# A change to a kernel

A Trainium2 kernel in raw Bass. Each change is traced through the code before it is run; then its result is given, and at the end why.

## The inputs

From the reference program:

~~~python
D_MODEL = 1024
BATCH = 1
SEQ = 256
DEPTH = 2
N_MIXERS = 4
N_HEADS = 8
HEAD_DIM = D_MODEL // N_HEADS
ROPE_THETA = 10000.0
Q_BLOCK = 128
HG_CHUNK = 64
DA_HALF = HEAD_DIM // 2
NSA_GROUPS = 2
NSA_HPG = N_HEADS // NSA_GROUPS
CMP_BLOCK = 32
CMP_STRIDE = 16
SLC_BLOCK = 64
SLC_TOPK = 16
WINDOW = 512
NSA_Q_BLOCK = 64
D_FF = 2816
N_EXPERTS = 8
TOP_K = 2
D_FF_EXPERT = 3584
MOE_BLOCK = 128
LN_EPS = 1e-5
NEG = -1e30
FORCE = 1e9
DEEPNORM_ALPHA = (2 * DEPTH) ** 0.25
DEEPNORM_BETA = (8 * DEPTH) ** -0.25
N_A_LAYERS = DEPTH // 2
N_B_LAYERS = DEPTH - N_A_LAYERS
CONV_WIDTH = 31
N_HEADS_2 = 16
HEAD_DIM_2 = D_MODEL // N_HEADS_2
D_FF_2 = 4 * D_MODEL
D_PLE = 256
EPS = 1e-6
NEG_BIG = -1e30
_drawn_inputs = setup_inputs
def setup_inputs(seed=0):
    out = dict(first_inputs(seed))
    for name, value in second_inputs(seed + 1).items():
        if name != "x":
            out[name + "_2"] = value
    return out
def setup_inputs(seed=0):
    import zlib
    import numpy as np
    out = dict(_drawn_inputs(seed))
    spreads = {}
    factors = {'hg_lb': 8.0,
     'hg_norm_g': 8.0,
     'da_norm_g': 8.0,
     'mix_norm_2': 3.388,
     'conv_b_pw1_2': 8.0,
     'conv_b_dw_2': 4.07,
     'conv_ln_g_2': 3.149,
     'conv_ln_b_2': 8.0,
     'conv_b_pw2_2': 2.697,
     'kv_norm_2': 6.17,
     'ple_norm_2': 8.0}
    for name, (base, spread) in spreads.items():
        noise = np.random.default_rng([zlib.crc32(name.encode()), seed]).standard_normal(out[name].shape)
        drawn = base * np.exp(spread * noise) if base else spread * noise
        out[name] = __import__('jax').numpy.asarray(drawn.astype(out[name].dtype))
    for name, factor in factors.items():
        out[name] = (out[name] * factor).astype(out[name].dtype)
    return out
~~~

## The kernel

This version passes the check below. Parts that the changes do not touch are left out, as marked.

~~~python
import math
from contextlib import ExitStack
import numpy as np
import concourse.bass as bass
from concourse import mybir
P = 128
D = 1024
SEQ = 256
NB = SEQ // P
KT = D // P
NH = 8
DEPTH = 2
W = 512
HALF = W // 2
# ... lines 15 to 34 left out
C_ID, C_AID, C_CAUS = 0, P, 2 * P
# ... lines 36 to 51 left out
def constant_table():
# ... lines 53 to 73 left out
    ang = (np.arange(SEQ, dtype=np.float32)[:, None] * inv[None, :]).astype(np.float32)
# ... lines 75 to 84 left out
class Plan:
# ... lines 86 to 93 left out
    def new_chunks(self, n, loads, half_last=False):
        first = self.chunk
        for c in range(first, first + n):
            for part in range(2):
                if (c, part) != (0, 0):
                    self.loaded[c % RING][part] += loads[c - first] if part == 0 or not half_last or c < first + n - 1 else 0
                    self.part_ready[c, part] = 16 * self.loaded[c % RING][part]
        self.chunk += n
        return first
    def use(self, chunk, part, told=None):
# ... lines 104 to 113 left out
    def use_mlp(self, chunks, down, g0):
        self.sums += NB
        for u in range(len(chunks) + 1):
# ... lines 117 to 119 left out
            if u >= 1:
                for x in down[u - 1]:
                    last = u == len(chunks) and x is down[u - 1][-1]
                    self.use(*x, ("acc", self.sums) if last else None)
# ... lines 124 to 142 left out
def _program(nc, t, ctx):
    def sb(name, shape, dt=F32):
        return ctx.enter_context(nc.sbuf_tensor(name, shape, dt))
    def sem(name):
        return ctx.enter_context(nc.semaphore(name))
    acc = ctx.enter_context(nc.psum_tensor("acc", [P, 4, W], F32))
    up = ctx.enter_context(nc.psum_tensor("up", [P, 2, W], F32))
    tp = ctx.enter_context(nc.psum_tensor("tp", [P, 2, W], F32))
    raw = sb("raw", [P, RAW, CH // 2])
# ... lines 152 to 159 stand in the diff
    half = sb("half", [P, 2, W])
    spare = raw[:, 2 * RING, :]
    wh = sb("wh", [P, SPLITS, CH // 2], F32R)
    wl = sb("wl", [P, SPLITS, CH // 2], F32R)
    hTh = sb("hTh", [P, 2, W], F32R)
    hTl = sb("hTl", [P, 2, W], F32R)
    arena = sb("arena", [P, 5, 2 * D])
    pe_parts = sb("pe_parts", [P, 2, W], F32R)
    vecs = sb("vecs", [P, 10, KT])
    cols, rowcols = vecs[:, 0:7, :], vecs[:, 7:10, :]
    wdw = sb("wdw", [P, KT, CONV])
    wr = sb("wr", [P, KT, NE])
    wf = sb("wf", [P, KT, NH2])
    wrh, wrl = (sb(n, [P, KT, NE], F32R) for n in ("wrh", "wrl"))
    wfh, wfl = (sb(n, [P, KT, NH2], F32R) for n in ("wfh", "wfl"))
    bnd = sb("bnd", [P, 2, 6])
    mv = sb("mv", [P, NB, 2])
    sc = sb("sc", [P, NB, 8])
    ss = sb("ss", [P, NB, NH])
    rs = sb("rs", [P, NB, NH])
    lam = sb("lam", [P, 4 * 64 + 8])
    gn = sb("gn", [P, P])
    att = sb("att", [P, 4, 8])
    few_rows = sb("few_rows", [P, 16 * NB * NE])
    rt = few_rows[:, :].rearrange("p (i b n) -> p i b n", i=16, b=NB)
    ex = lam[:, 0:8 * NE].rearrange("p (i n) -> p i n", i=8)
    slot = sb("slot", [P, NB, NE + MAX_EXTRA])
    gate = sb("gate", [P, NB, NE + MAX_EXTRA])
    extra = sb("extra", [P, 2 + MAX_EXTRA])
    extra_i = sb("extra_i", [P, 3 + MAX_EXTRA], I32)
    gs = lam[:, 260:261]
    fx = few_rows[:, :].rearrange("p (i b n) -> p i b n", i=8, b=NB)
    ncT = sb("ncT", [P, SEQ])
    few = ncT
    bf = sb("bf", [P, NH2])
    ident = cst[:, C_ID:C_ID + P]
# ... lines 196 to 204 left out
    as_cm = lambda a: a.rearrange("p (k n) -> p k n", k=KT)
# ... lines 206 to 208 left out
    lb_rows = arena[0:3 * KT, 0, 0:P]
    lb_cols = arena[:, 0, P:P + 4 * KT].rearrange("p (r k) -> p r k", r=4)
    lb_diag = arena[:, 0, D:2 * D].rearrange("p (k n) -> p k n", k=KT)
    lb_turned = acc[:, 0, 0:3 * KT].rearrange("p (r k) -> p r k", r=3)
# ... lines 213 to 216 left out
    hgS = [a.rearrange("p (s n) -> p s n", s=8)[:, 0:NS] for a in (flat(half[:, :, :]), lf[:, 0, :])]
    hgX = stage[:, 0, 0:P]
    hg_far = stage[:, 1, 0:2 * P].rearrange("p (i n) -> p i n", i=2)
    lev = hTh, hTl
    lfh, lfl = (a[:, :, :].rearrange("p k n -> p (k n)").rearrange("p (b n) -> p b n", b=NB) for a in (xTh, xTl))
# ... lines 222 to 228 left out
    xgh, xgl = xTh[:, :, 0:P], xTl[:, :, 0:P]
    y = as_tm(arena[:, 0, :])
    give_banks = [acc[:, 2, :], acc[:, 3, :], up[:, 0, :], up[:, 1, :]]
    kept = nc.dram_tensor("kept_rows", (SEQ, D), F32, kind="Internal").ap()
# ... lines 233 to 235 left out
    yeh, yel = xTh[:, :, P:2 * P], xTl[:, :, P:2 * P]
    pick = arena[:, 2, 0:2 * P].rearrange("p (b n) -> p b n", b=NB)
    give = arena[:, 2, 2 * P:4 * P].rearrange("p (b n) -> p b n", b=NB)
    pickT = hTl[:, 1, 0:2 * P]
    PADC = CONV - 1
    uT = flat(arena[:, 0:2, :])[:, 0:KT * (SEQ + PADC)].rearrange("p (k n) -> p k n", k=KT)
# ... lines 242 to 249 left out
    vec_rows = arena[0:10 * KT, 2, D:D + P]
    wdw_rows = arena[0:CONV, 0, D:2 * D]
    p_tm = [arena[:, 0, i * W:(i + 1) * W].rearrange("p (b n) -> p b n", b=NB) for i in range(DEPTH)]
    p_T = [half[:, i, :].rearrange("p (k n) -> p k n", k=2) for i in range(DEPTH)]
# ... lines 254 to 257 left out
    xq_first = [as_cm(flat(a[:, :, :])) for a in (hTh, hTl)]
    row_scale = [sc[:, b, 3:4] for b in range(NB)]
    def level_banks(n):
        return acc[:, 0:2, :] if n % 2 == 0 else tp[:, :, :]
# ... lines 262 to 266 left out
    def ring_k(c, n=KT):
# ... lines 268 to 281 left out
    FF_UNITS = D_FF // HALF
# ... lines 283 to 285 left out
    g_ff, t_ff = pl.take_steps([1] * (FF_UNITS * NB))
# ... lines 287 to 320 left out
    after = []
    for i in range(DEPTH):
# ... lines 323 to 337 left out
        d["g_ff"], d["t_ff"] = pl.take_steps([1] * NB + [0] * 14)
        pl.use_mlp([d["c_f"] + 2 * u for u in range(8)],
                   [[(d["c_f"] + 2 * u + 1, x) for x in range(2)] for u in range(8)], d["g_ff"])
        d["a_ff"] = NB * (8 + FF_UNITS + 4) + i * (16 + 2 * NB)
# ... lines 342 to 350 left out
    s_Th = sem("s_Th")
# ... lines 352 to 369 left out
    s_act = sem("s_act")
    s_st = sem("s_st")
    s_T = sem("s_T")
# ... lines 373 to 386 left out
    s_hid_hi, s_hid = sem("hidden_high"), sem("hidden_low")
# ... lines 388 to 412 left out
    told_by = {"used": s_used, "up": s_up, "acc": s_acc}
    def hidden(u, tile, tokens=slice(0, SEQ)):
        if u == 7:
            return [a[:, tile, tokens] for a in (xTh, xTl)]
        at = tile % 2 * SEQ
        return [a[:, tile // 2, at + tokens.start:at + tokens.stop] for a in (hTh, hTl)]
    def hidden_pair(u, x):
# ... lines 420 to 425 stand in the diff
        return ring[:, c % RING, part * (CH // 2):(part + 1) * (CH // 2)]
    block = ctx.enter_context(nc.Block())
    N_HGO, N_LN0, N_LN1, N_DAO, N_LN2 = (NB * i for i in range(5))
    N_CB, N_O, N_FIN = 5 * NB, 6 * NB, 7 * NB
    H_CV, H_F, H_G, H_Q, H_FIN = 0, (1, 4), (2, 5), 3, 6
    A_HG, A_FF, A_DA = 0, NB, 2 * NB
    A_PW2 = 3 * NB
    A_F0, A_O1, A_F1 = 4 * NB, 5 * NB, 6 * NB
    @block.sync
    def _(sp):
# ... lines 436 to 457 left out
        ld(ident, t["consts"][:, C_ID:C_ID + P], s_ident)
# ... lines 459 to 473 left out
        for u in range(FF_UNITS):
# ... lines 475 to 477 left out
            elif u == FF_UNITS - 1:
# ... lines 479 to 491 left out
        def load_half(at, t_, p, w, k, cols_, n, waits=True):
# ... lines 493 to 495 left out
            ld(raw[:, x % RAW, :].rearrange("p (k n) -> p k n", k=n), kp(w[k:k + n * P, cols_]), m_ready[x % RAW])
# ... lines 497 to 503 left out
        def expert(at, e, following):
# ... lines 505 to 507 left out
            for t_ in range(1, EU + 1):
                if t_ < EU:
                    load_gate_up(at, t_, (gate_w, up_w), t_)
                elif following is not None:
# ... lines 512 to 559 left out
    def _(pool):
# ... lines 561 to 571 left out
        with nc.allow_non_contiguous_dma(reason="small parameters"):
# ... lines 573 to 588 left out
            for i, s in enumerate(((t["ln_g"][0, 1], t["ln_b"][0, 1]), (t["ln_g"][1, 0], t["ln_b"][1, 0]),
# ... lines 590 to 594 left out
                if i == 1:
                    pool.wait_ge(at_og, NH * NB)
                    for x, a in enumerate((t["mix_norm_2"][0], t["mix_norm_2"][1], t["kv_norm_2"], t["ffn_norm_2"][0],
                                           t["ffn_norm_2"][1], t["ple_norm_2"][0], t["ple_norm_2"][1], t["conv_b_dw_2"][0],
                                           t["conv_ln_g_2"][0], t["conv_ln_b_2"][0])):
                        pool.dma_start(vec_rows[x * KT:(x + 1) * KT, :], a.rearrange("(k p) -> k p", p=P)).then_inc(s_rowform, 16)
                    pool.dma_start(wdw_rows, t["conv_w_dw_2"][0]).then_inc(s_rowform, 16)
            chain = 0
            def link(ins):
                nonlocal chain
                chain += 1
                ins.then_inc(p_ch, 1)
                pool.wait_ge(p_ch, chain)
# ... lines 608 to 661 left out
    def _(act):
        f = nc.scalar.activation
        chain = 0
        def link(ins):
            nonlocal chain
            chain += 1
            ins.then_inc(a_ch, 1)
            act.wait_ge(a_ch, chain)
        def copy_turn(t_, out, in_):
            act.wait_ge(s_T, t_ + 1)
            f(out, in_, ACT.Copy).then_inc(s_Te, 1)
# ... lines 673 to 678 left out
        def split(n=1):
            nonlocal nsplit
            for _ in range(n):
# ... lines 682 to 685 left out
                if q == 0:
                    act.wait_ge(s_first, 16)
                    f(wh[:, 0, 0:D], raw_half(0)[:, 0:D], ACT.Copy).then_inc(s_qh, 1)
                    act.wait_ge(s_second, 16)
                    f(wh[:, 0, D:2 * D], raw_half(0)[:, D:2 * D], ACT.Copy).then_inc(s_hi, 1)
# ... lines 691 to 697 left out
                f(wh[:, q % SPLITS, :], raw_half(q), ACT.Copy).then_inc(s_hi, 1)
                nsplit += 1
        def turn_hi(tt, out, in_, **kw):
            act.wait_ge(s_T, tt + 1)
            f(out, in_, ACT.Copy, **kw).then_inc(s_Th, 1)
        def to_channels(t0, gain=None, order=BLOCKS, places=range(2 * NB), hi=xTh):
            for x in places:
                b, q = order[x]
                tt = t0 + x
# ... lines 707 to 710 left out
                else:
                    act.wait_ge(s_T, tt + 1)
# ... lines 713 to 715 left out
        def step_copy(tt, dst, chunk, b, nk=4):
            copy_turn(tt, dst[:, nk * chunk:nk * chunk + nk, b * P:(b + 1) * P],
                      tp[:, tt % 2, 0:nk * P].rearrange("p (k n) -> p k n", k=nk))
        def step_copy_halves(tt, chunk, b, scale=1.0):
            act.wait_ge(s_T, tt + 1)
# ... lines 721 to 725 left out
        def step_act(g, out, in_, func, **kw):
            act.wait_ge(s_up, g + 1)
            f(out, in_, func, **kw).then_inc(s_act, 1)
            acts[0] += 1
# ... lines 730 to 743 left out
        def square_rows(stage, b):
# ... lines 745 to 748 left out
            f(squares, h[:, b, :], ACT.Square, accum_out=sc[:, b, 2:3]).then_inc(s_sq, 1)
# ... lines 750 to 752 left out
        def ple_out(n):
            act.wait_ge(s_pp, n + 1)
            f(p_out[:, n % 4 * W:(n % 4 + 1) * W], (acc[:, 0, :], acc[:, 1, :], up[:, 1, :], acc[:, 0, :])[n] if n < 4 else acc[:, n - 4, :],
              ACT.Copy).then_inc(s_ppe, 1)
        def last_squares(c, b):
# ... lines 758 to 760 left out
            f(squares[:, 0:W], h[:, b, c * W:(c + 1) * W], ACT.Square, accum_out=sc[:, b, 4 + c:5 + c]).then_inc(s_sq, 1)
# ... lines 762 to 765 left out
        def rows_from_sums(a0, blocks=range(NB)):
            for b in blocks:
                act.wait_ge(s_acc, a0 + b + 1)
                for q in range(2):
                    f(h[:, b, q * W:(q + 1) * W], acc[:, 2 * b + q, :], ACT.Copy).then_inc(s_h, 1)
# ... lines 771 to 779 left out
        for i, c in enumerate(HG_CHUNKS):
# ... lines 781 to 790 left out
            for b in range(NB):
                g = g_hg + NB * i + b
                func = ACT.Sigmoid if c in (2, 3, 6, 7) else ACT.Silu if c < 2 else ACT.Copy
                if g >= 2:
                    act.wait_ge(s_st, g - 1)
# ... lines 796 to 798 left out
            if i == 6:
                act.wait_ge(s_lbA, 1 + NB)
                f(lf_first[0], lf[:, :, 0:HALF], ACT.Copy).then_inc(hg_fh, 1)
                warm_up(ACT.Exp)
            if c in (2, 3):
                for b in range(NB):
                    act.wait_ge(s_lbD, 2 + (NB * (c - 2) + b) + 1)
                    f(lf[:, b, (c - 2) * W:(c - 1) * W], half[:, (g_hg + b) % 2, :], ACT.Ln).then_inc(s_lbA, 1)
# ... lines 807 to 811 left out
            if i == 3:
                act.wait_ge(s_big, 16)
                for b in range(NB):
                    f(lev[b][:, :, :], big[:, H_LEV + (1 - b) * P:H_LEV + (1 - b) * P + 2 * W].rearrange("p (a n) -> p a n", a=2),
                      ACT.Copy).then_inc(hg_lev, 1)
        act.wait_ge(s_lbA, 1 + 2 * NB)
        act.wait_ge(s_up, g_hg + 8 * NB)
        for n in range(NH * NB + 3):
            if n == 1:
                f(lfh[:, :, HALF:W], lf[:, :, HALF:W], ACT.Copy).then_inc(hg_fh, 1)
            elif 2 <= n < 2 + NB:
                f(lfh[:, n - 2, W:D], lf[:, n - 2, W:D], ACT.Copy).then_inc(hg_fh, 1)
# ... lines 824 to 827 left out
            if 3 <= n < NH * NB + 3:
# ... lines 829 to 831 left out
                if b == 0:
                    f(hgX, hg_cross, ACT.Copy).then_inc(hg_x, 1)
                f(up[:, m % 2, P:2 * P], up[:, m % 2, 0:P], ACT.Square, accum_out=ss[:, b, j:j + 1]).then_inc(hg_sq, 1)
# ... lines 835 to 840 left out
        def mlp(g0, ts, gate, width, down_halves, scale=None, after_turns=None, by_block=False):
            for u in range(len(ts) // NB):
# ... lines 843 to 849 left out
                last = u == len(ts) // NB - 1
# ... lines 851 to 853 left out
                for b in range(NB):
                    tt = ts[NB * u + b]
# ... lines 856 to 862 left out
        for w, w_hi in ((wr, wrh), (wf, wfh)):
            f(w_hi[:, :, :], w[:, :, :], ACT.Copy).then_inc(s_wh, 1)
        mlp(g_ff, t_ff, ACT.Silu, HALF, 1, by_block=True)
# ... lines 866 to 869 left out
        for c in range(6):
# ... lines 871 to 877 left out
            if c == 1:
                act.wait_ge(s_cst, 16)
                for part, src in ((ident_r, ident), (mask_r, causal[:, P:2 * P])):
                    f(part, src, ACT.Copy).then_inc(at_mask, 1)
# ... lines 882 to 891 left out
        for n in range(NA + 3):
            if n < NA:
                exps(n, n % NB, 0, pair_bank(n), 4)
            if 1 <= n <= NA:
# ... lines 896 to 898 left out
                f(half[:, m % 2, 0:w], tp[:, m % 2, 0:w], ACT.Copy).then_inc(at_Te, 1)
# ... lines 900 to 909 left out
        for i in range(DEPTH):
            f(half[:, i, :], up[:, i, :], ACT.Copy).then_inc(s_pTe, 1)
# ... lines 912 to 922 left out
        f(few[0:NE, :], up[0:NE, 0, 0:SEQ], ACT.Copy).then_inc(s_few, 1)
        act.wait_ge(s_turned_in, 1)
        f(vecs[:, :, :], tp[:, 0, 0:10 * KT].rearrange("p (a k) -> p a k", k=KT), ACT.Copy).then_inc(s_vecs, 1)
        f(wdw[:, :, :], tp[:, 1, 0:KT * CONV].rearrange("p (k j) -> p k j", j=CONV), ACT.Copy).then_inc(s_vecs, 1)
# ... lines 927 to 929 left out
        def split_half(at, t_, p):
# ... lines 931 to 938 left out
            f(wh[:, x % SPLITS, :], raw[:, x % RAW, :], ACT.Copy).then_inc(moe["hi"], 1)
        def gathered(at, q):
            act.wait_ge(moe["gath"], at(2, q + 1))
            f(xgh[:, 4 * q:4 * q + 4, :], acc[:, 2 + q, :].rearrange("p (k n) -> p k n", k=4), ACT.Copy).then_inc(moe["xgh"], 1)
        def turned_hidden(at, t_):
            act.wait_ge(moe["T"], at(EU, t_))
            f(hTh[:, 0, :], tp[:, 0, :], ACT.Copy).then_inc(moe["Th"], 1)
        def gate_act(at, t_):
            act.wait_ge(moe["gate"], at(EU, t_ + 1))
            wait_count(act, moe["st"], at(EU, t_))
            f(half[:, 0, :], up[:, 0, :], ACT.Silu).then_inc(moe["act"], 1)
        def expert_out(at):
            act.wait_ge(moe["down"], at(EU, EU))
            f(yeh, acc[:, 0:2, :].rearrange("p a (k n) -> p (a k) n", n=P), ACT.Copy, scale=gs[:, 0:1]).then_inc(moe["yeh"], 1)
        def expert(at, before, following):
            for t_ in range(1, EU + 1):
# ... lines 955 to 967 left out
                if t_ == 3 and before is None:
                    f(y, h[:, :, :], ACT.Copy, scale=ALPHA).then_inc(s_y, 1)
                if t_ == 5:
                    act.wait_ge(moe["turned"], at(1, 1))
                    f(pickT, tp[:, 1, 0:2 * P], ACT.Copy)
                    f(gs[:, :], tp[:, 1, 2 * P:2 * P + 1], ACT.Copy).then_inc(moe["pickT"], 1)
# ... lines 974 to 1020 left out
        def conv_sum(i):
            k = CV_PE[i]
            act.wait_ge(cv_tap, CONV * (i + 1))
            f(cT[:, k, :], acc[:, i, 0:SEQ], ACT.Identity, bias=rowcols[:, 0, k:k + 1]).then_inc(cv_sum, 1)
        def diagonals(xs):
            for x in xs:
# ... lines 1027 to 1030 left out
                f(diag[:, x % DIAGS, :], ident, ACT.Copy, scale=wdw[:, CV_PE[x // CONV], x % CONV:x % CONV + 1]).then_inc(cv_diag, 1)
        for c in range(4):
# ... lines 1033 to 1038 left out
            for b in range(NB):
# ... lines 1040 to 1042 left out
                f(half[:, b, HALF:W], half[:, b, HALF:W], ACT.Sigmoid).then_inc(s_act, 1)
# ... lines 1044 to 1053 left out
        for b in range(NB):
            for q in range(2):
                tt = T_cback + 2 * b + q
                copy_turn(tt, ctm[:, b, q * W:(q + 1) * W], tp[:, tt % 2, :])
        layer_norms()
        for b in range(NB):
            for q in range(2):
                tt = T_cn + 2 * b + q
                act.wait_ge(s_T, tt + 1)
                for k in range(4 * q, 4 * q + 4):
                    kk = slice((k % 4) * P, (k % 4 + 1) * P)
                    ins = f(stage[:, tt % 2, kk], tp[:, tt % 2, kk], ACT.Silu,
                            scale=rowcols[:, 1, k:k + 1], bias=rowcols[:, 2, k:k + 1])
                link(ins)
                f(xTh[:, 4 * q:4 * q + 4, b * P:(b + 1) * P], stage[:, tt % 2, :].rearrange("p (k n) -> p k n", k=4),
                  ACT.Copy).then_inc(s_Th, 1)
        split(2)
        for i, d in enumerate(after):
            if i == 1:
# ... lines 1073 to 1076 left out
                for c in range(4):
                    split()
                    if c == 1:
                        act.wait_ge(f_L, 1)
                        f(few[0:NH2, :], acc[0:NH2, 3, 0:SEQ], ACT.Copy).then_inc(s_few, 1)
                    if 1 <= c <= 2:
                        for b in range(NB):
                            tt = d["t_kv"][NB * (c - 1) + b]
                            act.wait_ge(s_T, tt + 1)
                            for z in kz:
                                ins = f(z[:, 4 * (c - 1):4 * c, b * P:(b + 1) * P],
                                        tp[:, tt % 2, :].rearrange("p (k n) -> p k n", k=4), ACT.Copy)
# ... lines 1089 to 1099 left out
                f(ncT[0:NH2, :], acc[0:NH2, 1, 0:SEQ], ACT.Copy, scale=-1.0).then_inc(f_ct, 1)
# ... lines 1101 to 1114 left out
                for n in range(NA + 2):
                    if n < NA:
                        exps(n, n % NB, NA, at_s[:, n % 2], 2)
                    if 1 <= n <= NA:
# ... lines 1119 to 1121 left out
                        f(half[:, m % 2, 0:w], tp[:, m % 2, 0:w], ACT.Copy).then_inc(at_Te, 1)
# ... lines 1123 to 1127 left out
                rows_from_sums(A_O1, [1])
            else:
                to_channels(d["T_f"], 3, places=BLOCK[0])
                split(1)
            to_channels(d["T_f"], 3 + i, places=BLOCK[1])
            split(1)
            hidden_freed = lambda u, x: pl.told[pl.halves.index((d["c_f"] + 2 * (u - 1) + 1, 1 if u == 1 else x))]
# ... lines 1135 to 1149 stand in the diff
                step_act(d["g_ff"] + b, half[:, b, :], up[:, b, :], ACT.Relu)
# ... lines 1151 to 1157 stand in the diff
                    activated(u, x)
                    if u == 7:
                        squared(u, x)
                split(2 if u == 7 else 3)
                if u < 7:
                    for x in range(2):
                        squared(u, x)
# ... lines 1165 to 1176 left out
            for c in range(2):
# ... lines 1178 to 1182 left out
                for b in range(NB):
                    if c == 0 and b == 1:
                        split()
                    if i == 1 and c == 1 and b == 1:
                        for n in range(2):
                            act.wait_ge(s_up, d["g_p"] + 4 + n)
                            cols_ = slice(n * HALF, (n + 1) * HALF)
                            f(half[:, b, cols_], (up[:, b, 0:HALF], acc[:, 0, 0:HALF])[n], ACT.Sigmoid, scale=row_scale[b]).then_inc(s_act, 1)
# ... lines 1191 to 1193 left out
                    step_act(d["g_p"] + NB * c + b, half[:, b, :], up[:, b, :], ACT.Sigmoid, scale=row_scale[b])
# ... lines 1195 to 1204 left out
        for b in range(NB):
            act.wait_ge(s_r, NB * H_FIN + b + 1)
            f(o[:, b, 0:W], o[:, b, 0:W], ACT.Copy, scale=row_scale[b]).then_inc(s_finA, 1)
    @block.vector
    def _(dve):
        V = nc.vector
        chain = 0
        def link(ins):
            nonlocal chain
            chain += 1
            ins.then_inc(d_ch, 1)
            dve.wait_ge(d_ch, chain)
        acts = [0]
        def wait_act():
            acts[0] += 1
            dve.wait_ge(s_act, acts[0])
# ... lines 1221 to 1305 left out
        def turn_lo(out, hi, in_):
            wait_turn()
            V.tensor_tensor(out, in_, hi.bitcast(F32), ALU.subtract).then_inc(s_Te, 1)
        def to_channels(t0, gain=None, src=None, order=BLOCKS, places=range(2 * NB), parts=(xTh, xTl)):
            for i in places:
                b, q = order[i]
                tt = t0 + i
# ... lines 1313 to 1346 left out
        for i, c in enumerate(HG_CHUNKS):
            if i < 7:
                split()
            for b in range(NB):
# ... lines 1351 to 1358 left out
                if c in (2, 3):
# ... lines 1360 to 1365 left out
                    dve.sem_inc(s_st, 1)
                elif c < 2:
                    V.tensor_copy(st, hf).then_inc(s_st, 1)
                elif c < 6:
                    V.tensor_copy(v[:, b, (c - 4) * W:(c - 3) * W], hf).then_inc(s_st, 1)
                else:
                    V.tensor_tensor(o[:, b, (c - 6) * W:(c - 5) * W].rearrange("p (j n) -> p j n", n=P),
                                    hf.rearrange("p (j n) -> p j n", n=P),
                                    gn[:, :].unsqueeze(1).broadcast_to([P, 4, P]), ALU.mult).then_inc(s_st, 1)
                last_turn[g % 2] = t_hg[s] if t_hg[s] is not None else last_turn[g % 2]
            e3 = lb_cols
            if i == 2:
# ... lines 1378 to 1382 left out
                V.tensor_tensor(lb_diag, ident.unsqueeze(1).broadcast_to([P, KT, P]),
                                e3[:, 3, :].unsqueeze(2).broadcast_to([P, KT, P]), ALU.mult).then_inc(lb_D, 1)
            if i < 7:
                split()
            if i == 0:
# ... lines 1388 to 1392 left out
                V.tensor_tensor(e3[:, 0:3, :], e3[:, 0:3, :], e3[:, 3:4, :].broadcast_to([P, 3, KT]), ALU.subtract).then_inc(s_lbD, 1)
# ... lines 1394 to 1440 left out
        def mlp(g0, ts, width, off, down_halves, scale=None, after_turns=None, by_block=False):
            for u in range(len(ts) // NB):
                if u > 0 or not by_block:
                    split()
                for b in range(NB):
# ... lines 1446 to 1456 left out
                    ins.then_inc(s_st, 1)
                last = u == len(ts) // NB - 1
# ... lines 1459 to 1481 left out
        mlp(g_ff, t_ff, HALF, HALF, 1, by_block=True)
# ... lines 1483 to 1489 left out
        for s in range(12):
# ... lines 1491 to 1506 left out
            if c < 4:
# ... lines 1508 to 1519 left out
                dve.sem_inc(s_st, 1)
            else:
                V.tensor_copy(v[:, b, (c - 4) * W:(c - 3) * W], src).then_inc(s_st, 1)
# ... lines 1523 to 1609 left out
        def turned_hidden(at, t_):
            dve.wait_ge(moe["Th"], at(EU, t_))
            V.tensor_tensor(hTl[:, 0, :], tp[:, 0, :], hTh[:, 0, :].bitcast(F32), ALU.subtract).then_inc(moe["Te"], 1)
        def gate_times_up(at, t_):
            dve.wait_ge(moe["act"], at(EU, t_ + 1))
            dve.wait_ge(moe["up"], at(EU, t_ + 1))
            V.tensor_tensor(stage[:, 0, :], half[:, 0, :], up[:, 1, :], ALU.mult).then_inc(moe["st"], 1)
# ... lines 1617 to 1620 left out
        def add(at, n, bank):
# ... lines 1622 to 1624 left out
            V.tensor_tensor(yb, yb, bank, ALU.add).then_inc(moe["added"], 1)
        def expert(at, before, following, column, by_dma=False):
# ... lines 1627 to 1705 left out
        for s in range(8):
# ... lines 1707 to 1719 left out
            V.tensor_tensor(stage[:, g % 2, 0:HALF], hf[:, 0:HALF], hf[:, HALF:W], ALU.mult).then_inc(s_st, 1)
# ... lines 1721 to 1752 left out
        for i, d in enumerate(after):
            if i == 1:
# ... lines 1755 to 1758 left out
                for s in range(8):
# ... lines 1760 to 1771 left out
                    V.tensor_scalar(dst, up[:, g % 2, :], row_scale[b], None, ALU.mult).then_inc(s_st, 1)
# ... lines 1773 to 1795 left out
                for s in range(4):
# ... lines 1797 to 1802 left out
                    V.tensor_scalar(stage[:, g % 2, :], up[:, g % 2, :], HD2 ** -0.5, row_scale[s % NB], ALU.mult, ALU.mult).then_inc(s_st, 1)
                    if s == 1:
                        split(2)
                for n in range(NA + 3):
                    if n < NA:
# ... lines 1808 to 1812 left out
                        for c in range(2):
                            ins = V.scalar_tensor_tensor(at_s[:, n % 2, c, 0:w], score_banks(n)[:, c, 0:w],
                                                         cb[:, b, 2 * j + c:2 * j + c + 1], causal[:, SEQ - w:SEQ],
# ... lines 1816 to 1834 left out
                dve.sem_inc(s_norm, NB)
                to_channels(d["T_o"])
                split(3)
            if i == 1:
                to_channels(d["T_f"], 4, places=BLOCK[0])
            split(1)
            to_channels(d["T_f"], 3 + i, places=BLOCK[1])
# ... lines 1842 to 1850 stand in the diff
                dve.wait_ge(s_hid_hi, hidden_no(i, u, x))
                V.tensor_tensor(lo, stage[:, x, :], hi.bitcast(F32), ALU.subtract).then_inc(s_hid, 1)
            def sums_scaled(b):
                dve.wait_ge(s_acc, (A_F1 if i else A_F0) + b + 1)
                for q in range(2):
                    hb = h[:, b, q * W:(q + 1) * W]
                    V.scalar_tensor_tensor(hb, acc[:, 2 * b + q, :], row_scale[b], hb, ALU.mult, ALU.add).then_inc(s_h, 1)
            for b in range(NB):
                if b == 1:
                    split()
# ... lines 1861 to 1867 stand in the diff
                    squared(u, x)
                    if u == 7:
                        low(u, x)
                split(2 if u == 7 else 3)
                if u < 7:
                    for x in range(2):
                        low(u, x)
# ... lines 1875 to 1890 left out
            for s in range(4):
# ... lines 1892 to 1900 left out
                if i == 1 and s == 3:
                    for n in range(2):
                        cols_ = slice(n * HALF, (n + 1) * HALF)
                        hb = h[:, b, c * W + n * HALF:c * W + (n + 1) * HALF]
                        wait_act()
                        link(V.tensor_tensor(stage[:, g % 2, cols_], half[:, g % 2, cols_],
                                             p_rows[:, b, c * W + n * HALF:c * W + (n + 1) * HALF], ALU.mult))
                        link(V.tensor_tensor(hb, hb, stage[:, g % 2, cols_], ALU.add))
                        V.scalar_tensor_tensor(stage[:, g % 2, cols_], hb, 1.0, hb, ALU.mult, ALU.mult,
# ... lines 1910 to 1912 left out
                link(V.tensor_tensor(stage[:, g % 2, :], half[:, g % 2, :], p_rows[:, b, c * W:(c + 1) * W], ALU.mult))
                hb = h[:, b, c * W:(c + 1) * W]
                link(V.tensor_tensor(hb, hb, stage[:, g % 2, :], ALU.add))
                dve.sem_inc(s_st, 1)
# ... lines 1917 to 1945 left out
    def _(pe):
        mm = nc.tensor.matmul
        def turn_bank(tt):
            if tt >= 2:
                pe.wait_ge(s_Te, tt - 1)
        def turn_place(t0, src, x, order=BLOCKS):
            b, q = order[x]
            tt = t0 + x
            turn_bank(tt)
            for k in range(4):
                ins = nc.tensor.transpose(tp[:, tt % 2, k * P:(k + 1) * P], src[:, b, (4 * q + k) * P:(4 * q + k + 1) * P], ident)
            ins.then_inc(s_T, 1)
        def keep_busy(bank, n):
            for _ in range(n):
                mm(bank[:, 0:P], ident, ident, start=True, stop=True)
# ... lines 1961 to 1975 left out
        def few_columns(n, w_hi, w_lo, done, bank=up[:, 0, :]):
            for k in range(KT):
                for i, (w, x) in enumerate(((w_hi, xTh), (w_lo, xTh), (w_hi, xTl))):
                    ins = mm(bank[0:n, 0:SEQ], w[:, k, :], x[:, k, :], start=(k == 0 and i == 0),
                             stop=(k == KT - 1 and i == 2))
# ... lines 1981 to 1989 left out
        def half_products(out, b, w, part, start=True, second=None, first_block=None, before_low=None):
            hi, lo = (a[:, :, b * P:(b + 1) * P] for a in (xTh, xTl)) if b > 0 or first_block is None else first_block
            for k in range(4):
                if k == 2 and second is not None:
                    second()
                x = 4 * part + k
                mm(out, hi[:, x, :], w[0][:, k, :], start=start and x == 0, stop=False)
                mm(out, lo[:, x, :], w[0][:, k, :], start=False, stop=False)
            if before_low is not None:
                before_low()
            for k in range(4):
# ... lines 2001 to 2011 stand in the diff
        def xT_part(t0, order, b, part):
            pe.wait_ge(s_Te, t0 + order.index((b, part)) + 1)
        def unit(g0, c, t0, behind=None, order=BLOCKS, middle=None, bank_read=None, first_block=None, last_by_half=False):
            for part in range(2):
                q, w = next_half(4)
                if q == 0:
# ... lines 2018 to 2020 left out
                for b in range(NB):
# ... lines 2022 to 2024 left out
                    if part == 0 and g >= 2:
                        if bank_read is None:
                            pe.wait_ge(s_st, g - 1)
                        else:
                            bank_read(g)
                    if last_by_half and b == NB - 1:
                        for n, bank in enumerate((up[:, g % 2, 0:HALF], acc[:, 0, 0:HALF])):
                            ins = half_products(bank, b, [a[:, :, n * HALF:(n + 1) * HALF] for a in w], part)
# ... lines 2033 to 2046 left out
        def unit_by_block(g0, t0, enter, first_block=None):
            halves = [next_half(4) for _ in range(2)]
            for b in range(NB):
                g = g0 + b
                enter(b, 0)
                if g >= 2:
                    pe.wait_ge(s_st, g - 1)
                for part, (q, w) in enumerate(halves):
# ... lines 2055 to 2061 left out
                    elif b == NB - 1:
                        ins.then_inc(s_used, 1)
        def project(g0, ts, chunks, t0, nk, enter=None, order=BLOCKS, middle=None, before_last=None, bank_read=None,
                    first_block=None, last_by_half=False):
            def behind(c):
                for b in range(NB):
                    s = NB * c + b
                    if s >= 0 and ts[s] is not None:
                        turn_step(g0 + s, ts[s], nk)
# ... lines 2071 to 2083 left out
        def out_product(t0, inside_last=None):
# ... lines 2085 to 2092 left out
            for b in range(NB):
                for part, (q, w) in enumerate(halves):
# ... lines 2095 to 2099 left out
                    elif b == NB - 1:
                        ins.then_inc(s_used, 1)
        def mlp(g0, ts, t0, tiles, down_halves, enter=None, order=BLOCKS, before_last=None, inside_last=None):
            units = len(ts) // NB
            def down(u, b, q, w, x, ready, inside=None):
                if ready:
                    pe.wait_ge(s_Te, ts[NB * u + b] + 1)
                for k in range(2):
# ... lines 2108 to 2110 left out
                    for n in range(2):
                        c_ = slice(n * W, (n + 1) * W)
                        for part in (hTh, hTl):
                            mm(acc[:, 2 * b + n, :], part[:, b, t_], w[0][:, k, c_], start=False, stop=False)
                pe.wait_ge(s_lo, q + 1)
                for k in range(2):
                    t_ = slice((2 * x + k) * P, (2 * x + k + 1) * P)
                    for n in range(2):
                        ins = mm(acc[:, 2 * b + n, :], hTh[:, b, t_], w[1][:, k, n * W:(n + 1) * W], start=False,
# ... lines 2120 to 2151 left out
        def bound_turn(part):
            if part == 1:
                pe.wait_ge(s_lb, 16)
                nc.tensor.transpose(acc[:, 0, 0:3 * KT], lb_rows, ident[0:3 * KT, 0:3 * KT]).then_inc(lb_T, 1)
# ... lines 2156 to 2174 left out
        project(g_hg, t_hg, 8, T_x, 4, middle=lambda c: {0: bound_turn, 3: bound_rows, 7: first_levels}.get(c), bank_read=lambda g: pe.wait_ge(s_act, g - 1))
# ... lines 2176 to 2263 left out
        def da_read(g):
            if g - 2 - g_da < 4 * NB:
                pe.wait_ge(da_rotated, g - 1 - g_da)
            else:
                pe.wait_ge(s_st, g - 1)
        project(g_da, t_da, 6, T_da, 4, enter_da, bank_read=da_read, middle=lambda c: first_da if c == 5 else None)
        pe.wait_ge(s_st, g_da + 12)
# ... lines 2271 to 2288 left out
        for n, bank in enumerate((acc[:, 0, :], acc[:, 1, :], up[:, 1, :])):
# ... lines 2290 to 2372 left out
        def give_back(at, b, banks):
            pe.wait_ge(moe["pickT"], at(1, 1))
            for n, bank in enumerate(banks):
                mm(bank, pickT[:, b * P:(b + 1) * P], yeh[:, 4 * n:4 * n + 4, :], start=True, stop=False)
                mm(bank, pickT[:, b * P:(b + 1) * P], yel[:, 4 * n:4 * n + 4, :], start=False, stop=True).then_inc(moe["give"], 1)
# ... lines 2378 to 2383 left out
        def expert(at, before, following, by_dma=False):
# ... lines 2385 to 2429 left out
        def turn_ready(t0, stage, places, order=BLOCKS):
# ... lines 2431 to 2447 left out
        def taps(i):
            k = CV_PE[i]
            for j in range(CONV):
                x = CONV * i + j
                pe.wait_ge(cv_diag, x + 1)
                mm(acc[:, i, 0:SEQ], diag[:, x % DIAGS, :], uT[:, k, j:j + SEQ], start=(j == 0),
# ... lines 2454 to 2465 left out
        for b in range(NB):
            for q in range(2):
                tt = T_cback + 2 * b + q
                turn_bank(tt)
                for k in range(4):
                    ins = nc.tensor.transpose(tp[:, tt % 2, k * P:(k + 1) * P], cT[:, 4 * q + k, b * P:(b + 1) * P], ident)
                ins.then_inc(s_T, 1)
        residual(ident)
        turn_rows(T_cn, ctm, normed(N_CB), (up[:, 0, :], 18))
        out_product(T_cn, lambda: turn_ready(after[0]["T_f"], H_F[0], BLOCK[0]))
        for i, d in enumerate(after):
            if i == 1:
# ... lines 2478 to 2480 left out
                def gate_logits(part):
                    if part == 0:
                        few_columns(NH2, wfh, wfl, f_L, acc[:, 3, :])
                    else:
                        pe.wait_ge(s_few, 2)
                        for b in range(NB):
                            ins = nc.tensor.transpose(acc[:, 2, b * NH2:(b + 1) * NH2], few[0:NH2, b * P:(b + 1) * P], ident[0:NH2, 0:NH2])
# ... lines 2488 to 2501 left out
                def enter_q(b, part):
# ... lines 2503 to 2505 left out
                    if (b, part) == (0, 1):
                        pe.wait_ge(f_D, 3)
                        for z in range(NB):
                            ins = nc.tensor.transpose(acc[0:NH2, 1, z * P:(z + 1) * P], fx[:, 5, z, :], ident)
# ... lines 2510 to 2520 left out
                def fox_turns(m, b):
                    for c in range(2):
                        for kb in range(b + 1):
                            at = (c * (b + 1) + kb) * P
                            ins = nc.tensor.transpose(tp[:, m % 2, at:at + P], at_p[:, m % 2, c, kb * P:(kb + 1) * P], ident)
                    return ins
                def fox_outs(m, j, b):
                    for c in range(2):
                        for kb in range(b + 1):
                            at = (c * (b + 1) + kb) * P
                            ins = mm(acc[:, m % 2, c * HD2:(c + 1) * HD2], half[:, m % 2, at:at + P],
# ... lines 2532 to 2534 left out
                residual(ident, [1])
                turn_rows(d["T_o"], o, normed(N_O))
                residual(ident, [0])
                out_product(d["T_o"], lambda: turn_ready(d["T_f"], H_F[1], BLOCK[0]))
            def enter_ff(b, part):
                if (b, part) == (0, 1):
                    turn_ready(d["T_f"], H_F[i], BLOCK[1])
            def hidden_unit(u):
                for part in range(2):
# ... lines 2544 to 2570 stand in the diff
                if u > 0 and b == 0:
                    pe.wait_ge(s_hid, hidden_no(i, u, x))
                def rows_of(tile):
                    if u == 0:
                        return [a[:, b, tile * P:(tile + 1) * P] for a in (hTh, hTl)]
                    return hidden(u, tile, slice(b * P, (b + 1) * P))
                for k in range(2):
# ... lines 2578 to 2590 left out
            unit_by_block(d["g_ff"], d["T_f"], enter_ff)
# ... lines 2592 to 2600 left out
            for b in range(NB):
                for x, (q, w) in enumerate(halves):
# ... lines 2603 to 2606 left out
                    elif b == NB - 1:
# ... lines 2608 to 2614 left out
            project(d["g_p"], [None] * 4, 2, d["T_g"], 4, enter_gate,
                    bank_read=lambda g: pe.wait_ge(s_act, d["a_ff"] + 16 + g - 1 - d["g_p"]), last_by_half=i == 1, middle=lambda c: turn_first if i == 0 and c == 1 else None)
# ... lines 2617 to 2622 left out
def declare(nc, inputs):
# ... lines 2624 to 2630 left out
    t["out"] = nc.dram_tensor("out", (1, SEQ, D), F32, kind="ExternalOutput").ap()
# ... lines 2632 to 2639 left out
~~~

## The check

Each version is built for the chip and then run in the instruction-level simulator with its race detector on. The run must end, and the outputs must be finite and agree with the reference within bounds. A version can fail by a data race, a semaphore race, a deadlock, NaN or inf, wrong values, a read of memory that it has not written, or a refusal by the build. The simulator fills memory that was never written with NaN and refuses most reads of bytes that still belong to an earlier tile. The race detector takes semaphore waits and drains, with what follows from them, as order. Queue order serves between TensorE's matmuls and transposes, except in the row-tile case below; on another engine it does not order a compute instruction's write after an earlier compute instruction's read, whatever the distance. It also counts as data races, when nothing orders them, two engines on one PSUM bank and 32-partition quadrant, reads included; two matmuls from different row tiles of one tiling mode into one bank and quadrant; and two Pool instructions in which different Q7 cores both read or both write the same 16 partitions, the cores being counted from each operand's start partition. A wait on an engine's compute instruction covers its earlier compute instructions. Most reads of SBUF or PSUM bytes last written under another tensor's name are refused, padding included.

## Change 1, to the kernel above

~~~diff
--- before.py
+++ after.py
@@ -152,8 +152,8 @@
     ring = raw[:, 0:2 * RING, :].rearrange("p (c a) n -> p c (a n)", a=2)
     cst = sb("cst", [P, C_END])
     h = sb("h", [P, NB, D])
-    xTh = sb("xTh", [P, KT, SEQ], F32R)
-    xTl = sb("xTl", [P, KT, SEQ], F32R)
+    xT = sb("xT", [P, 2, KT, SEQ], F32R)
+    xTh, xTl = xT[:, 0], xT[:, 1]
     big = sb("big", [P, H_END])
     rows = big[:, 0:2 * D]
     stage = sb("stage", [P, 2, W])
@@ -420,6 +420,8 @@
         if u == 7:
             return [flat(a[:, 2 * x:2 * x + 2, :]) for a in (xTh, xTl)]
         return [a[:, x, :] for a in (hTh, hTl)]
+    def hidden_banks(x):
+        return (up, tp)[x]
     hidden_no = lambda i, u, x: 14 * i + 2 * (u - 1) + x + 1
     def raw_half(q):
         c, part = pl.halves[q]
@@ -1135,15 +1137,13 @@
             def activated(u, x):
                 g = d["g_ff"] + NB * u + x
                 act.wait_ge(s_st, g - 1)
-                if u > 1:
-                    act.wait_ge(s_hid_hi, hidden_no(i, u - 1, x))
-                step_act(g, half[:, x, :], up[:, x, :], ACT.Relu)
+                step_act(g, half[:, x, :].rearrange("p (a n) -> p a n", a=2), hidden_banks(x)[:, :, SEQ:W], ACT.Copy)
             def squared(u, x):
-                act.wait_ge(s_act, d["a_ff"] + NB * u + x + 1)
+                act.wait_ge(s_st, d["g_ff"] + NB * u + x + 1)
                 if u < 7:
                     told, count = hidden_freed(u, x)
                     act.wait_ge(told_by[told], count)
-                f(hidden_pair(u, x)[0], half[:, x, :], ACT.Square).then_inc(s_hid_hi, 1)
+                f(hidden_pair(u, x)[0], stage[:, x, :], ACT.Copy).then_inc(s_hid_hi, 1)
             for b in range(NB):
                 if b == 1:
                     split()
@@ -1151,7 +1151,7 @@
             split()
             for b in range(NB):
                 tt = d["t_ff"][b]
-                turn_hi(tt, hTh[:, b, :], tp[:, tt % 2, :])
+                turn_hi(tt, hTh[:, b, :], acc[:, 2 * b, :])
             for u in range(1, 8):
                 split()
                 for x in range(2):
@@ -1842,9 +1842,15 @@
             split(1)
             def squared(u, x):
                 wait_act()
+                if u > 0:
+                    both = half[:, x, :].rearrange("p (a n) -> p a n", a=2)
+                    link(V.tensor_tensor(both, both, hidden_banks(x)[:, :, 0:SEQ], ALU.add))
                 if u > 1:
                     dve.wait_ge(s_hid, hidden_no(i, u - 1, x))
-                V.tensor_tensor(stage[:, x, :], half[:, x, :], half[:, x, :], ALU.mult).then_inc(s_st, 1)
+                if u == 0:
+                    V.tensor_tensor(stage[:, x, :], half[:, x, :], half[:, x, :], ALU.mult).then_inc(s_st, 1)
+                else:
+                    V.scalar_tensor_tensor(stage[:, x, :], half[:, x, :], 0.0, half[:, x, :], ALU.max, ALU.mult).then_inc(s_st, 1)
             def low(u, x):
                 hi, lo = hidden_pair(u, x)
                 dve.wait_ge(s_st, d["g_ff"] + NB * u + x + 1)
@@ -1861,7 +1867,7 @@
                 squared(0, b)
             split()
             for b in range(NB):
-                turn_lo(hTl[:, b, :], hTh[:, b, :], tp[:, d["t_ff"][b] % 2, :])
+                turn_lo(hTl[:, b, :], hTh[:, b, :], acc[:, 2 * b, :])
             for u in range(1, 8):
                 split()
                 for x in range(2):
@@ -2001,11 +2007,13 @@
                 x = 4 * part + k
                 ins = mm(out, hi[:, x, :], w[1][:, k, :], start=False, stop=x == KT - 1)
             return ins
-        def turn_step(g, tt, nk):
+        def turn_step(g, tt, nk, bank=None):
             pe.wait_ge(s_st, g + 1)
-            turn_bank(tt)
+            if bank is None:
+                turn_bank(tt)
+                bank = tp[:, tt % 2, :]
             for k in range(nk):
-                ins = nc.tensor.transpose(tp[:, tt % 2, k * P:(k + 1) * P], stage[:, g % 2, k * P:(k + 1) * P], ident)
+                ins = nc.tensor.transpose(bank[:, k * P:(k + 1) * P], stage[:, g % 2, k * P:(k + 1) * P], ident)
             ins.then_inc(s_T, 1)
         def xT_ready(b, t0):
             pe.wait_ge(s_Te, t0 + 2 * b + 2)
@@ -2544,27 +2552,27 @@
                     q, w = next_half(4)
                     pe.wait_ge(s_hi, q + 1)
                     for tile in range(4):
-                        if part == 0 and tile % 2 == 0:
-                            pe.wait_ge(s_act, d["a_ff"] + NB * u + tile // 2 - 1)
-                        out = up[:, tile // 2, tile % 2 * SEQ:(tile % 2 + 1) * SEQ]
+                        if part == 0 and u == 1 and tile < 2:
+                            pe.wait_ge(s_act, d["a_ff"] + tile + 1)
+                        elif part == 0 and u > 1 and tile % 2 == 0:
+                            pe.wait_ge(s_st, d["g_ff"] + NB * (u - 1) + tile // 2 + 1)
+                        out = hidden_banks(tile // 2)[:, tile % 2, :]
                         cols_ = slice(tile * P, (tile + 1) * P)
                         for k in range(4):
-                            first = part == 0 and k == 0 and tile % 2 == 0
-                            x = 4 * part + k
-                            mm(out, w[0][:, k, cols_], xTh[:, x, :], start=first, stop=False)
-                            mm(out, w[0][:, k, cols_], xTl[:, x, :], start=False, stop=False)
+                            mm(out.rearrange("p (a n) -> p a n", a=2), w[0][:, k, cols_], xT[:, :, 4 * part + k, :],
+                               start=part == 0 and k == 0, stop=False)
                         if tile == 0:
                             pe.wait_ge(s_lo, q + 1)
                         for k in range(4):
-                            last = part == 1 and k == 3 and tile % 2 == 1
-                            ins = mm(out, w[1][:, k, cols_], xTh[:, 4 * part + k, :], start=False, stop=last)
+                            ins = mm(out[:, 0:SEQ], w[1][:, k, cols_], xTh[:, 4 * part + k, :], start=False,
+                                     stop=part == 1 and k == 3)
                         if part == 1 and tile % 2 == 1:
                             ins.then_inc(s_up, 1)
                     if part == 0:
                         ins.then_inc(s_used, 1)
                         if u == 1:
                             for b in range(NB):
-                                turn_step(d["g_ff"] + b, d["t_ff"][b], 4)
+                                turn_step(d["g_ff"] + b, d["t_ff"][b], 4, acc[:, 2 * b, :])
             def down(u, b, q, w, x, inside=None):
                 if u == 0 and x == 0:
                     pe.wait_ge(s_Te, d["t_ff"][b] + 1)
~~~

### Trace

1. The diff in order.
 - `xTh`, `xTl` become views of one F32R tensor `xT [P,2,KT,SEQ]`.
 - `hidden_banks(x)` gives `up` for x=0 and `tp` for x=1.
 - ACT `activated` copies columns SEQ:W of both banks into `half[:, x]` and loses its `s_hid_hi` wait. ACT `squared` waits on `s_st` and copies `stage` into the high hidden part. `turn_hi` reads `acc[:, 2*b]`.
 - DVE `squared` adds columns 0:SEQ into `half`, then forms max(h,0)*h in `stage`. `turn_lo` reads `acc[:, 2*b]`.
 - PE `turn_step` takes an optional bank and then skips `turn_bank`.
 - PE `hidden_unit` has new waits, one bank per tile, and a 512-column matmul over `xT[:, :, k, :]`.

2. Layout. `xT` is 2*8*256*4 = 16384 bytes per partition, the same as the two old tensors. `xT[:, 0]` is a contiguous [P,8,256] view, so `"p k n -> p (k n)"` and the slices `xTh[:, :, 0:P]` still form. Writes and reads of these bytes all carry the name `xT`. The left-out uses of `xTh` cannot be inspected.

3. Matmul legality. The moving operand is [128,2,256] = 512 columns, and its partitions come from dim 0 alone. The output is one whole bank, 2 KiB. As the Trainium skill's PSUM page states, one output may fill one bank, and the first flag clears that bank. `start=part == 0 and k == 0` occurs once per tile, and each tile owns a bank: tile 0 up0, tile 1 up1, tile 2 tp0, tile 3 tp1. Eight merged products put hi·w0 in columns 0:256 and lo·w0 in 256:512; `out[:, 0:SEQ]` then adds hi·w1. No second start touches the bank. Does the missing stop on 256:512 matter? The old code likewise put its only stop on the odd tile's half, and a stop changes nothing in the written bits.

4. Value. `half` is viewed as (a=2, n=256). `hidden_banks(x)[:, :, SEQ:W]` gives the low products of tiles 2x and 2x+1, and the DVE adds `[:, :, 0:SEQ]`. This matches `hidden`, where `at = tile % 2 * SEQ`. max(h,0)*h is relu squared. Unit 0 keeps Relu and h*h. High is the F32R copy of `stage`, low is `stage` minus high. The same three products are summed. The add has one PSUM input, so the one-PSUM-input limit holds, and `link` separates it from the next read of `half`.

5. Entry to unit 1. Tile 0 waits `s_act` a_ff+1 and tile 1 waits a_ff+2: the ACT reads of up0 and up1 for unit 0. The DVE did not read `up` in unit 0. Tiles 2 and 3 have no wait of their own, so does anyone still read `tp`? Its last tenants are the T_f turns, read by ACT and then by the DVE, which increments `s_Te`. Unit 0 reads every xT place of both blocks, so PE must already hold all T_f counts of `s_Te`. The exact wait sits in left-out lines of `unit_by_block`, unchanged. The t_ff turns no longer touch `tp`.

6. The turns of unit 0 into acc0 and acc2, without `turn_bank`. Might somebody still read acc? Block b's turn waits `s_st` g_ff+b+1, which follows unit 0 on block b, which follows the turning of `h[:, b]`, itself built from acc banks 2b and 2b+1. Those reads are therefore ordered. After the turn, ACT and then the DVE read acc[2b], and `down` on u=0, x=0 waits `s_Te` t_ff[b]+1 before writing there. PE turning into acc2 while ACT reads acc0 involves different banks.

7. Middle trip, u=2, x=0. PE tile 0 waits `s_st` g_ff+3, the final DVE instruction of squared(1,0); a wait on it covers the earlier add that read `up`, and that DVE work followed `wait_act`, hence ACT's read. Tile 2 waits g_ff+4, covering `tp`. `s_up` increments at part 1, tile 1, when both `up` banks are complete; ACT reads `up` while PE writes `tp`. ACT reads x=1 from `tp` while the DVE reads `up`. No bank is shared.

8. Buffers in that trip. ACT writes `half[:, x]` after `s_st` ≥ g-1 = g_ff+2(u-1)+x+1, so squared(u-1,x) is done. The removed `s_hid_hi` wait guarded ACT's own read of `half`, which is gone after unit 0; unit 0's reader was the DVE. `stage[:, x]` for u>1 waits `s_hid` of (u-1,x), and `low` had waited `s_hid_hi`, so ACT's read is covered. For u=1 the earlier PE read of `stage` is closed by `turn_lo`, which follows `s_Th` and hence `s_T`, for both blocks.

9. Deadlock. PE hidden_unit(2) now needs DVE squared(1,*), standing after one `split()`. By the plan, PE runs down(0) between them, and that needs both its halves split. The DVE makes the halves of hidden_unit(2) in `split(3)`, after squared(1,*). Thus the new wait asks for nothing beyond what PE already required. ACT squared(u) waits for DVE squared(u), which waits only on ACT's activated(u) and the DVE's own older `low`. For u=7 ACT goes activated, squared for x=0, then x=1, and the DVE goes squared, low: no cycle.

10. Last trip, u=7. ACT writes `xTh[:, 0:2]` for x=0 and `xTh[:, 2:4]` for x=1 while PE may still be in part 1, tiles 2 and 3. Part 1 reads k=4..7 of both halves through the strided operand `xT[:, :, 4*part + k, :]`. Real bytes do not meet; part 0's reads of k=0..3 precede the `s_up` increment. Only a detector using the operand's bounding span would see `xTl[:, 0:4]` inside it.

11. After unit 7. T_g turns write `tp` and the gate project writes `up`. Both come after the waits of PE's `down(7)` on `s_hid` for (7,0) and (7,1); the DVE counts those after its reads of `up` and `tp`. `half` is rewritten by ACT after ACT itself waited `s_st` g_ff+16. The surrounding lines are partly left out, but this order comes through `s_hid`.

12. Weighing. No fault was found. The riskiest new access is PE's write of tp0 and tp1 in unit 1 without a wait of its own, closed by unit 0's need for all turned blocks; for later units `pe.wait_ge(s_st, d["g_ff"] + NB * (u - 1) + tile // 2 + 1)` closes it. The strided span at u=7 and hidden uses of `xTh` remain as small risks. The forecast is a pass.

Verdict before the run: it passes the check (chance of passing: 82 in 100).

### Result

The version passed the check. It also gave the right result on a Trainium2 chip.

## Why change 1 passed

A near version failed with a data race:

~~~text
PsumBankConflict: PSUM bank conflict (core 0): PE WRITE(acc) and the earlier Activation READ(acc) both use PSUM bank 1, partitions 0-31, and nothing orders them: the earlier instruction is Activation instruction #1105 and engine PE is only synchronized with Activation instructions through #1104.
Prior Instruction I-3636 : ACT Activation wait:S[s_T]>=88 out=[dt.float32r@hTh_set+512:[[1024, 128], [1, 512]]] in=[dt.float32@acc_set+512:[[2048, 128], [1, 512]], 0, 1, 0] func=ActivationFunctionType.Copy  update:S[s_Th]++1
[cut]
~~~

From that version to this one:

~~~diff
--- before.py
+++ after.py
@@ -1152,5 +1152,5 @@
             for b in range(NB):
                 tt = d["t_ff"][b]
-                turn_hi(tt, hTh[:, b, :], acc[:, b, :])
+                turn_hi(tt, hTh[:, b, :], acc[:, 2 * b, :])
             for u in range(1, 8):
                 split()
@@ -1868,5 +1868,5 @@
             split()
             for b in range(NB):
-                turn_lo(hTl[:, b, :], hTh[:, b, :], acc[:, b, :])
+                turn_lo(hTl[:, b, :], hTh[:, b, :], acc[:, 2 * b, :])
             for u in range(1, 8):
                 split()
@@ -2573,5 +2573,5 @@
                         if u == 1:
                             for b in range(NB):
-                                turn_step(d["g_ff"] + b, d["t_ff"][b], 4, acc[:, b, :])
+                                turn_step(d["g_ff"] + b, d["t_ff"][b], 4, acc[:, 2 * b, :])
             def down(u, b, q, w, x, inside=None):
                 if u == 0 and x == 0:
~~~

The tight place is the pair of unit 0 turns now put into `acc`, where the `down` products also accumulate. `turn_step(..., 4, acc[:, 2 * b, :])` uses banks 0 and 2. Block b's sums are read from `acc[:, 2 * b + q, :]`, so block 0 owns banks 0 and 1, and block 1 owns banks 2 and 3. Before writing them, `down` at u=0, x=0 does `pe.wait_ge(s_Te, d["t_ff"][b] + 1)`. `turn_lo` raises `s_Te` after ACT's `turn_hi`, so each turn's readers are finished before its owner block writes.

The near version used `acc[:, b, :]`. Its block 1 turn lay in bank 1, which block 0's `down` writes while waiting only for block 0's turn. The message shows exactly this reader: I-3636 reads `acc_set+512` (bank 1) into `hTh_set+512` (b=1), and PE is ordered only through Activation #1104, one instruction short of #1105. The PE writer is not named; likely it is a `down` product of block 0.

The deciding rule comes from the message and the Trainium skill's PSUM page: two engines on one bank and quadrant must be ordered, whatever the address.

The trace in hindsight. The forecast was right. Step 6 decided it: "`down` on u=0, x=0 waits `s_Te` t_ff[b]+1 before writing there". It did not spell out that block 1's turn must stay out of banks 0 and 1, which block 0's `down` writes after waiting only for its own turn; that is the point of 2*b. Step 10 is false in one part. ACT's write of `xTh[:, 2:4]` for x=1 cannot meet PE in tiles 2 and 3 of part 1: it follows `activated(7, 1)`, whose `s_up` wait is met only when tile 3 of part 1 is complete. Only the x=0 writes, `xTh[:, 0:2]` and the DVE's `xTl[:, 0:2]`, can overlap those tiles, so the span doubt concerned `xTl[:, 0:2]` and not `xTl[:, 0:4]`. The forecast does not depend on this. Recounted: the waits g_ff+3, g_ff+4 and g_ff+16, and the `half` reuse at g_ff+2(u-1)+x+1, all hold. Steps 5, 9 and 11 rest partly on left-out lines (`unit_by_block`, the order of `down`, the gate part). The pass settles, for the simulator, the strided span doubt of step 10 and the missing wait for tiles 2 and 3 in step 5; the chip run showed right results.

To carry over. When a transpose is moved into an accumulator bank, check for each block that the first product writing that bank waits for that same block's readers; a wait only for an earlier block's turn leaves the bank open.
